# A change to a kernel

A Trainium2 kernel in raw Bass. Each change is traced through the code before it is run; then its result is given, and at the end why.

## The inputs

From the reference program:

~~~python
D_MODEL = 1024
BATCH = 1
SEQ = 256
DEPTH = 2
MEM_LEN = 256
EPS = 1e-6
ROPE_THETA = 10000.0
A_HEADS = D_MODEL // 128
A_HEAD_DIM = 64
A_WIDTH = A_HEADS * A_HEAD_DIM
MOBA_BLOCK = 256
MOBA_TOPK = 3
MOBA_QCHUNK = 32
B_HEADS = D_MODEL // 128
B_NOPE = 64
B_ROPE = 32
B_VDIM = 64
B_Q_LORA = 3 * D_MODEL // 8
B_KV_LORA = D_MODEL // 4
B_WIDTH = B_HEADS * B_VDIM
ATTN_QBLOCK = 128
X_HEADS = 4
X_HEAD_DIM = 128
X_WIDTH = X_HEADS * X_HEAD_DIM
D_FF = ((8 * D_MODEL // 3 + 255) // 256) * 256
IN_WIDTH = 3 * A_WIDTH + B_Q_LORA + B_KV_LORA + B_ROPE + 2 * D_MODEL
kernel_name = "hybrid_moba_mla_gated_trunk"
F32 = jnp.float32
_drawn_inputs = setup_inputs
def setup_inputs(seed: int = 0) -> dict:
    key = jax.random.key(seed)
    ks = jax.random.split(key, 24)
    out_scale = (2 * DEPTH) ** -0.5
    def dense(k, shape, fan_in, scale=1.0):
        return jax.random.normal(k, shape, F32) * (scale * fan_in ** -0.5)
    def gain(k, shape):
        return 1.0 + 0.05 * jax.random.normal(k, shape, F32)
    L = DEPTH
    offsets = jax.random.randint(ks[2], (BATCH,), 0, 1024, dtype=jnp.int32)
    positions = offsets[:, None] + jnp.arange(SEQ, dtype=jnp.int32)[None, :]
    return {
        "x": jax.random.normal(ks[0], (BATCH, SEQ, D_MODEL), F32),
        "mem": jax.random.normal(ks[1], (BATCH, MEM_LEN, D_MODEL), F32),
        "positions": positions,
        "norm_mix": gain(ks[3], (L, D_MODEL)),
        "w_in": dense(ks[4], (L, D_MODEL, IN_WIDTH), D_MODEL),
        "q_lat_norm": gain(ks[5], (L, B_Q_LORA)),
        "w_uq": dense(ks[6], (L, B_Q_LORA, B_HEADS * (B_NOPE + B_ROPE)), B_Q_LORA),
        "kv_lat_norm": gain(ks[7], (L, B_KV_LORA)),
        "w_ukv": dense(ks[8], (L, B_KV_LORA, B_HEADS * (B_NOPE + B_VDIM)), B_KV_LORA),
        "w_branch_a": dense(ks[9], (L, A_WIDTH, D_MODEL), A_WIDTH),
        "w_branch_b": dense(ks[10], (L, B_WIDTH, D_MODEL), B_WIDTH),
        "w_out": dense(ks[11], (L, D_MODEL, D_MODEL), D_MODEL, out_scale),
        "norm_xattn": gain(ks[12], (L, D_MODEL)),
        "norm_mem": gain(ks[13], (L, D_MODEL)),
        "w_xq": dense(ks[14], (L, D_MODEL, X_WIDTH), D_MODEL),
        "w_xkv": dense(ks[15], (L, D_MODEL, 2 * X_WIDTH), D_MODEL),
        "w_xo": dense(ks[16], (L, X_WIDTH, D_MODEL), X_WIDTH, out_scale),
        "norm_ffn": gain(ks[17], (L, D_MODEL)),
        "w_gate_up": dense(ks[18], (L, D_MODEL, 2 * D_FF), D_MODEL),
        "w_down": dense(ks[19], (L, D_FF, D_MODEL), D_FF, out_scale),
        "norm_final": gain(ks[20], (D_MODEL,)),
    }
def setup_inputs(seed=0):
    import zlib
    import numpy as np
    out = dict(_drawn_inputs(seed))
    spreads = {}
    factors = {'norm_mix': 6.069,
     'q_lat_norm': 8.0,
     'kv_lat_norm': 8.0,
     'norm_xattn': 8.0,
     'norm_mem': 8.0}
    for name, (base, spread) in spreads.items():
        noise = np.random.default_rng([zlib.crc32(name.encode()), seed]).standard_normal(out[name].shape)
        drawn = base * np.exp(spread * noise) if base else spread * noise
        out[name] = __import__('jax').numpy.asarray(drawn.astype(out[name].dtype))
    for name, factor in factors.items():
        out[name] = (out[name] * factor).astype(out[name].dtype)
    return out
~~~

## The kernel

This version passes the check below. Parts that the changes do not touch are left out, as marked.

~~~python
from contextlib import ExitStack
import math
import numpy as np
import concourse.bass as bass
from concourse import mybir
F32 = mybir.dt.float32
F32R = mybir.dt.float32r
BF16 = mybir.dt.bfloat16
I32 = mybir.dt.int32
ALU = mybir.AluOpType
ACT = mybir.ActivationFunctionType
AX = mybir.AxisListType
P = 128
D = 1024
T = 256
TT = T // P
DEPTH = 2
DC = D // P
EPS = 1e-6
THETA = 10000.0
HA, DA = 8, 64
HB, NOPE, ROPE, VB = 8, 64, 32, 64
DB = NOPE + ROPE
QL, KL = 384, 256
LAT = QL + KL + ROPE
ZC = (QL + KL) // P
HX, DX = 4, 128
FF = 2816
FS = 256
NSLICE = FF // FS
HEADS = HA + HB
ALL_HEADS = HEADS + HX
SCALE_A = DA ** -0.5
SCALE_B = DB ** -0.5
SCALE_X = DX ** -0.5
MASKED = -1e30
Z_BANK = (6, 7, 0, 1, 2)
SPLIT = 2048
# ... lines 39 to 46 stand in the diff
G_MIX, G_X, G_MEM, G_FFN, G_LAT = 0, DC, 2 * DC, 3 * DC, 4 * DC
GAINS = G_LAT + ZC
# ... lines 49 to 58 left out
def tile_cut(n):
    if n in (T_LAT, T_LAT + 1):
        return 3, LAT
    if n == T_LAT + 2:
        return 2, LAT
    if T_UQ <= n < T_UKV:
        return 3, 384
    if n == T_UKV:
# ... lines 67 to 73 stand in the diff
    return s // 2 if s < HA else s - HA // 2
def last_head(u):
    return 2 * u + 1 if u < HA // 2 else u + HA // 2
class Steps:
    def __init__(self, eng, sem):
        self.eng, self.sem, self.base, self.n = eng, sem, 0, 0
    def start(self, base):
        self.base, self.n = base, 0
    def done(self, ins):
        self.n += 1
# ... lines 84 to 90 stand in the diff
        def sem(name):
            return ctx.enter_context(nc.semaphore(name))
        raw = [sb(f"raw{i}", [P, SPLIT]) for i in range(SLOTS)]
        w_hi = [sb(f"w_hi{i}", [P, SPLIT], F32R) for i in range(SLOTS)]
        w_lo = [sb(f"w_lo{i}", [P, SPLIT], F32R) for i in range(SLOTS)]
        x = sb("x", [P, DC, T])
        h_hi = sb("h_hi", [P, DC, T], F32R)
        h_lo = sb("h_lo", [P, DC, T], F32R)
        mem = sb("mem", [P, DC, T])
        m_hi = sb("m_hi", [P, DC, T], F32R)
# ... lines 101 to 106 stand in the diff
        q_b = sb("q_b", [P, TT, HB, DB])
        k_b = sb("k_b", [P, TT, HB, DB])
# ... lines 109 to 114 left out
        o_hi, o_lo = oz[:, 0, :, :], oz[:, 1, :, :]
        region = sb("region", [P, 16, T])
        flat = region[:, :, :].rearrange("p a b -> p (a b)")
        z = flat[:, 0:TT * LAT].rearrange("p (t n) -> p t n", t=TT)
        z_sq = flat[:, TT * LAT:TT * LAT + TT * (QL + KL)].rearrange("p (t n) -> p t n", t=TT)
        gate = region
# ... lines 121 to 127 stand in the diff
        prob = [sb(f"prob{i}", [P, 3 * P]) for i in range(2)]
        prob_t = [sb(f"prob_t{i}", [P, 3 * P]) for i in range(2)]
# ... lines 130 to 134 left out
        rstd_row = rstd_both[:, 0:T]
        rstd_col = rstd_both[:, T:T + TT]
        mem_rstd = sb("mem_rstd", [P, T + TT])
        mem_row, mem_col = mem_rstd[:, 0:T], mem_rstd[:, T:T + TT]
# ... lines 139 to 145 stand in the diff
        pos_f = sb("pos_f", [P, TT])
        angle, turns, trig = (q_b[:, :, :, :].rearrange("p t h n -> p (t h n)")[:, 192 * i:192 * i + 192]
# ... lines 148 to 152 left out
        ident = sb("ident", [P, P])
        ident_h = sb("ident_h", [P, P], BF16)
        mask = sb("mask", [P, P], BF16)
        mean_of = sb("mean_of", [P, P])
        ps = ctx.enter_context(nc.psum_tensor("ps", [P, 8, 512], F32))
        raw_landed = [sem(f"raw_landed{i}") for i in range(SLOTS)]
        w_hi_done = sem("w_hi_done")
        w_lo_done = sem("w_lo_done")
        tile_used = sem("tile_used")
        x_loaded = sem("x_loaded")
        mem_loaded = sem("mem_loaded")
        const_loaded = sem("const_loaded")
        consts_made = sem("consts_made")
# ... lines 166 to 171 stand in the diff
        gains_ready = sem("gains_ready")
        rope_mul = sem("rope_mul")
        rope_sum = sem("rope_sum")
# ... lines 175 to 198 left out
        o_lo_done = sem("o_lo_done")
# ... lines 200 to 209 left out
        g_scaled = sem("g_scaled")
        g_tanh = sem("g_tanh")
        hidden_gated = sem("hidden_gated")
# ... lines 213 to 227 stand in the diff
        @block.sync
        def _(sp):
# ... lines 230 to 236 left out
            def source(n):
# ... lines 238 to 261 left out
                if n < T_XO:
                    return xkv_v, 4 * (n - T_XV), half
                if n < T_FFN:
# ... lines 265 to 278 stand in the diff
                    sp.wait_ge(w_lo_done, l * TILES + n + 1)
                    load(l, n + SLOTS)
                with sp.Fori(0, LOOPS) as k:
                    for j in range(3):
                        sp.wait_ge(w_lo_done, l * TILES + k * 3 + (T_LOOP - SLOTS + j + 1))
                        slot = (T_LOOP + j) % SLOTS
                        if j == 1:
                            src = down_v[l, :, bass.ds(k * 2 + 2, 2), :]
                            dst = with_slots[slot].rearrange("p (c n) -> p c n", c=2)
                        else:
# ... lines 289 to 304 stand in the diff
        @block.gpsimd
        def _(pool):
            step = Steps(pool, pool_step)
# ... lines 308 to 316 left out
            def add_squares(src, ready, done):
                for p in range(4):
                    ready(p)
                    pair = src[:, 2 * p:2 * p + 2, :].rearrange("p c t -> p (c t)")
                    step.done(nc.gpsimd.tensor_tensor(temp[:, p, :], pair, pair, ALU.mult))
                    if p:
                        last = nc.gpsimd.tensor_tensor(temp[:, 0, :], temp[:, 0, :], temp[:, p, :], ALU.add)
# ... lines 324 to 331 stand in the diff
                add_squares(x, lambda p: pool.wait_ge(x_ready, l * 12 + p + 1), sums_ready)
                for i in range(4):
                    pool.wait_ge(rope_mul, l * 4 + i + 1)
                    out = (q_a, k_a)[i // 2][:, i % 2, :]
# ... lines 336 to 341 stand in the diff
                for t in range(TT):
                    last = nc.gpsimd.tensor_tensor(k_b[:, t, :, NOPE:DB],
                                                   ka[:, t, :].unsqueeze(1).broadcast_to([P, HB, ROPE]),
                                                   kb[:, t, :].unsqueeze(1).broadcast_to([P, HB, ROPE]), ALU.add)
                last.then_inc(kpe_sum, 1)
                for i in range(4):
                    pool.wait_ge(qb_mul, l * 4 + i + 1)
                    half, t = divmod(i, 2)
                    a = temp[:, 1 + i // 2, 256 * (i % 2):256 * (i % 2) + 128].rearrange("p (h n) -> p h n", h=4)
                    b = temp[:, 1 + i // 2, 256 * (i % 2) + 128:256 * (i % 2) + 256]\
# ... lines 352 to 369 stand in the diff
                    act.wait_ge(tile_used, l * TILES + (n - SLOTS + 2))
                elif n == 2:
                    act.wait_ge(tile_used, l * TILES + 1)
# ... lines 373 to 382 stand in the diff
                for c in chunks:
                    if c % 2 == 0:
                        act.wait_ge(x_ready, l * 12 + 4 * norm + c // 2 + 1)
                    nc.scalar.activation(h_hi[:, c, :], x[:, c, :], ACT.Copy,
                                         scale=gain[:, g0 + c:g0 + c + 1]).then_inc(h_hi_done, 1)
# ... lines 388 to 407 left out
            def merge_split(l, p):
                act.wait_ge(merge_ready, l * 4 + p + 1)
                nc.scalar.activation(h_hi[:, 2 * p:2 * p + 2, :], gate[:, 2 * p:2 * p + 2, :],
                                     ACT.Copy).then_inc(merge_hi, 1)
# ... lines 412 to 427 stand in the diff
                                             scale=rstd_col[:, t:t + 1]).then_inc(lat_copied, 1)
                split(l, T_V + 2)
# ... lines 430 to 533 left out
                with act.Fori(0, LOOPS) as k:
                    def loop_split(j):
# ... lines 536 to 538 left out
                        act.wait_ge(tile_used, l * TILES + k * 3 + (n - SLOTS + 2))
                        nc.scalar.activation(w_hi[slot][:, :], raw[slot][:, :], ACT.Copy).then_inc(w_hi_done, 1)
                    hidden_split(l * NSLICE + k + 1)
                    loop_split(0)
# ... lines 543 to 550 stand in the diff
            V = nc.vector
            def split(l, n):
                dve.wait_ge(w_hi_done, l * TILES + n + 1)
                c, m = tile_cut(n % TILES)
                V.tensor_tensor(w_lo[n % SLOTS][:, 0:c * m], raw[n % SLOTS][:, 0:c * m],
                                w_hi[n % SLOTS][:, 0:c * m].bitcast(F32), ALU.subtract).then_inc(w_lo_done, 1)
# ... lines 557 to 571 left out
            dve.wait_ge(act_step, 2)
            for c_t, s_t, f0, m in ((cos_a, sin_a, 0, 32), (cos_b, sin_b, 32, 16)):
                V.tensor_copy(c_t[:, :, 0:m], trig[:, 1, :, f0:f0 + m])
                V.tensor_copy(c_t[:, :, m:2 * m], trig[:, 1, :, f0:f0 + m])
# ... lines 576 to 581 stand in the diff
                n = src.shape[-1]
                v, t = work[:, 0:n], work[:, n:2 * n]
                step.done(V.tensor_scalar(v, src, EPS, None, ALU.add))
                step.done(V.tensor_scalar(y.bitcast(I32), v.bitcast(I32), -0.5, float(0x5F3759DF), ALU.mult, ALU.add))
                for i in range(3):
                    step.done(V.tensor_tensor(t, y, y, ALU.mult))
                    step.done(V.scalar_tensor_tensor(out=t, in0=t, scalar=-0.5, in1=v, op0=ALU.mult, op1=ALU.mult))
                    last = V.scalar_tensor_tensor(out=y, in0=t, scalar=1.5, in1=y, op0=ALU.add, op1=ALU.mult)
                    if i < 2:
# ... lines 591 to 601 stand in the diff
                for c in chunks:
                    dve.wait_ge(h_hi_done, l * 24 + 8 * norm + c + 1)
                    V.scalar_tensor_tensor(out=h_lo[:, c, :], in0=x[:, c, :], scalar=gain[:, g0 + c:g0 + c + 1],
                                           in1=h_hi[:, c, :].bitcast(F32), op0=ALU.mult,
                                           op1=ALU.subtract).then_inc(h_lo_done, 1)
# ... lines 607 to 652 left out
            def add_to_x(pair, b, factor):
                V.scalar_tensor_tensor(out=x[:, 2 * pair:2 * pair + 2, :], in0=banks(b), scalar=factor,
                                       in1=x[:, 2 * pair:2 * pair + 2, :], op0=ALU.mult,
                                       op1=ALU.add).then_inc(x_ready, 1)
# ... lines 657 to 667 left out
            def hidden_scale(b):
                V.tensor_tensor(ff_g, banks(b), wide(rstd_row[:, :], 2), ALU.mult).then_inc(g_scaled, 1)
            def hidden_gate(i):
                dve.wait_ge(g_tanh, i + 1)
# ... lines 672 to 693 stand in the diff
                step.done(last)
                used(l, T_Q + 1)
# ... lines 696 to 701 left out
                rope_a(l, 3)
# ... lines 703 to 708 stand in the diff
                rstd(lat_rstd[:, :, :].rearrange("p t n -> p (t n)"), lat_ms[:, :, :].rearrange("p t n -> p (t n)"),
                     work).then_inc(lat_rstd_ready, 1)
# ... lines 711 to 749 left out
                for s in range(HEADS):
# ... lines 751 to 754 left out
                    if s % 2 == 0:
# ... lines 756 to 762 stand in the diff
                        head_norm(l, s)
                        dve.wait_ge(m_hi_done, l * 8 + g + 1)
                        V.scalar_tensor_tensor(out=m_lo[:, g, :], in0=mem[:, g, :],
                                               scalar=gain[:, G_MEM + g:G_MEM + g + 1],
                                               in1=m_hi[:, g, :].bitcast(F32), op0=ALU.mult,
# ... lines 768 to 773 stand in the diff
                    used(l, T_XK + j)
                    V.tensor_tensor(xk[:, 2 * j:2 * j + 2, :], banks(2 + j), wide(mem_row[:, :], 2),
                                    ALU.mult).then_inc(xk_copied, 1)
# ... lines 777 to 800 left out
                for j, b in enumerate(((4, 5), (6, 7), (0, 1), (2, 3))):
                    used(l, T_OUT + j)
                    add_to_x(j, b, 0.5)
                    if j < 3:
# ... lines 805 to 814 stand in the diff
                    step.done(V.reciprocal(row_inv[j][:, :], row_sum[j][:, :]))
                    for t in range(TT):
                        last = V.tensor_scalar(xp[j][:, t, :], xp[j][:, t, :], row_inv[j][:, t:t + 1], None, ALU.mult)
                    last.then_inc(prob_ready, 1)
# ... lines 819 to 835 left out
                for r in range(2):
                    dve.wait_ge(o_hi_done, l * 10 + 8 + r + 1)
                    V.tensor_tensor(o_lo[:, 2 * r:2 * r + 2, :], banks(4 + r),
                                    o_hi[:, 2 * r:2 * r + 2, :].bitcast(F32), ALU.subtract).then_inc(o_lo_done, 1)
                split(l, T_XO + 2)
                used(l, T_XO)
                add_to_x(0, 6, 1.0)
# ... lines 843 to 862 stand in the diff
                hidden_scale(4)
# ... lines 864 to 867 left out
                with dve.Fori(0, LOOPS) as k:
# ... lines 869 to 877 left out
                    dve.wait_ge(tile_used, l * TILES + k * 3 + (T_LOOP + 2))
                    hidden_scale(4)
# ... lines 880 to 900 stand in the diff
            def cut(n):
                c, m = tile_cut(n)
                hi = w_hi[n % SLOTS][:, 0:c * m].rearrange("p (c n) -> p c n", c=c)
                lo = w_lo[n % SLOTS][:, 0:c * m].rearrange("p (c n) -> p c n", c=c)
                return hi, lo
# ... lines 906 to 919 left out
            def three(out, hi, lo, c, col, ah, al, begin, end, open_bank=False):
                wh, wl = hi[:, c, col:col + P], lo[:, c, col:col + P]
# ... lines 922 to 935 stand in the diff
                for c in range(DC):
# ... lines 937 to 940 left out
            def halves(b):
                return [ps[:, b, 0:T], ps[:, b, T:2 * T]]
            def split_done(l, n):
# ... lines 944 to 958 stand in the diff
                    pe.wait_ge(qb_copied, l * 4 + 4)
# ... lines 960 to 992 left out
            def attend(l, s):
                pe.wait_ge(prob_copied, l * ALL_HEADS + s + 1)
                r = s // 2
                if r >= 2 and s % 2 == 0:
                    pe.wait_ge(o_lo_done, l * 10 + r - 1)
                part = slice(64 * (s % 2), 64 * (s % 2) + 64)
                v = [v_a[:, t, DA * s:DA * s + DA] if s < HA else v_b[:, t, s - HA, :] for t in range(TT)]
                mm(ps[part, r % 2, 0:T], v[0], prob_t[s % 2][:, 0:T], start=True, stop=False)
# ... lines 1001 to 1007 stand in the diff
                    split_done(l, T_Q + i)
                    hi, lo = cut(T_Q + i)
                    for c in range(4):
                        h_ready(l, 0, 4 * i + c)
                        for t in range(TT):
                            ah = h_hi[:, 4 * i + c, t * P:t * P + P]
                            al = h_lo[:, 4 * i + c, t * P:t * P + P]
                            mm(ps[:, 4 + t, :], ah, hi[:, c, :], start=(i + c == 0), stop=False)
# ... lines 1016 to 1033 stand in the diff
                             i == 1).then_inc(tile_used, 1)
                    if i == 0:
                        pe.wait_ge(lat_copied, l * 4 + 4)
                        pe.wait_ge(rope_mul, l * 4 + 4)
# ... lines 1038 to 1089 left out
                for j, bank in enumerate((4, 6, 0, 2)):
                    split_done(l, T_OUT + j)
                    as_chunks_come(T_OUT + j, h_hi, h_lo, [ps[:, bank, 0:T], ps[:, bank + 1, 0:T]],
                                   lambda c: pe.wait_ge(merge_lo, l * 4 + max(2, c // 2 + 1))
                                   if j == 0 and c % 2 == 0 else None).then_inc(tile_used, 1)
                for j, bank in enumerate((4, 6)):
                    split_done(l, T_XQ + j)
# ... lines 1097 to 1104 stand in the diff
                        ins = mm(ps[:, j, t * T:t * T + T], xq[:, j, t * P:t * P + P], xk[:, j, :], start=True,
                                 stop=True)
                    ins.then_inc(scored, 1)
# ... lines 1108 to 1118 left out
                def x_attend(j):
# ... lines 1120 to 1125 left out
                    ins.then_inc(attended, 1)
                x_turn(0)
                for j in range(HX):
# ... lines 1129 to 1155 stand in the diff
                pe.wait_ge(a_lo_done, l * NSLICE + 1)
                down((T_FFN + 3) % SLOTS, first=True).then_inc(tile_used, 1)
                split_done(l, T_FFN + 4)
                by_feature(T_FFN + 4, h_hi, h_lo, halves(5)).then_inc(tile_used, 1)
                with pe.Fori(0, LOOPS) as k:
                    pe.wait_ge(w_lo_done, l * TILES + k * 3 + (T_LOOP + 1))
                    pe.wait_ge(g_scaled, l * NSLICE + k + 2)
                    by_feature(T_LOOP, h_hi, h_lo, halves(4)).then_inc(tile_used, 1)
                    pe.wait_ge(w_lo_done, l * TILES + k * 3 + (T_LOOP + 2))
                    pe.wait_ge(a_lo_done, l * NSLICE + k + 2)
# ... lines 1166 to 1175 stand in the diff
    def columns(g, chunks):
        g = np.asarray(g)
        g = g.reshape(g.shape[:-1] + (chunks, P))
        return np.moveaxis(g, -1, 0)
# ... lines 1180 to 1186 stand in the diff
        "xT": np.asarray(inputs["x"])[0].T, "memT": np.asarray(inputs["mem"])[0].T,
        "positions": np.asarray(inputs["positions"]).reshape(TT, P).T, "freqs": np.tile(freq, (P, 1)), "gains": gains,
# ... lines 1189 to 1191 left out
        arrays[n] = np.asarray(inputs[n])
    arrays = {n: np.ascontiguousarray(a) for n, a in arrays.items()}
# ... lines 1194 to 1200 stand in the diff
~~~

## The check

Each version is built for the chip and then run in the instruction-level simulator with its race detector on. The run must end, and the outputs must be finite and agree with the reference within bounds. A version can fail by a data race, a semaphore race, a deadlock, NaN or inf, wrong values, a read of memory that it has not written, or a refusal by the build. The simulator fills memory that was never written with NaN and refuses most reads of bytes that still belong to an earlier tile. The race detector takes semaphore waits and drains, with what follows from them, as order. Queue order serves between TensorE's matmuls and transposes, except in the row-tile case below; on another engine it does not order a compute instruction's write after an earlier compute instruction's read, whatever the distance. It also counts as data races, when nothing orders them, two engines on one PSUM bank and 32-partition quadrant, reads included; two matmuls from different row tiles of one tiling mode into one bank and quadrant; and two Pool instructions in which different Q7 cores both read or both write the same 16 partitions, the cores being counted from each operand's start partition. A wait on an engine's compute instruction covers its earlier compute instructions. Most reads of SBUF or PSUM bytes last written under another tensor's name are refused, padding included.

## Change 1, to the kernel above

~~~diff
--- before.py
+++ after.py
@@ -39,8 +39,9 @@
 T_Q, T_K, T_LAT, T_V, T_UQ, T_UKV, T_GATE = 0, 2, 4, 7, 9, 11, 12
 T_XK, T_BRANCH, T_OUT, T_XQ, T_XV, T_XO, T_FFN = 20, 22, 26, 30, 32, 34, 36
 T_LOOP = T_FFN + 5
-LOOPS = NSLICE - 2
-T_LAST = T_LOOP + 3 * LOOPS
+LOOPS = NSLICE - 3
+T_END = T_LOOP + 3 * LOOPS
+T_LAST = T_END + 3
 TILES = T_LAST + 1
 SLOTS = 3
 assert TILES % SLOTS == 0 and T_LOOP % SLOTS == 2
@@ -67,7 +68,7 @@
         return 2, 1024
     if n < T_UQ or T_BRANCH <= n < T_OUT or T_XV <= n < T_FFN:
         return 4, 512
-    if n == T_FFN + 3 or n == T_LAST:
+    if n in (T_FFN + 3, T_LAST - 1, T_LAST):
         return 2, D
     return 8, 256
 def turn_of(s):
@@ -84,7 +85,7 @@
         ins.then_inc(self.sem, 1)
         self.eng.wait_ge(self.sem, self.base + self.n)
 def trunk(nc, xT, memT, positions, freqs, gains, w_in, w_uq, w_ukv, w_branch_a, w_branch_b, w_out,
-          w_xq, w_xkv, w_xo, w_gate_up, w_down, outT):
+          w_xq, w_xkv, w_xo, w_gate_up, w_down, out):
     with ExitStack() as ctx:
         def sb(name, shape, dt=F32):
             return ctx.enter_context(nc.sbuf_tensor(name, shape, dt))
@@ -101,6 +102,8 @@
         m_lo = sb("m_lo", [P, DC, T], F32R)
         a_hi = m_hi[:, 0:2, :]
         a_lo = m_lo[:, 0:2, :]
+        a_hi_last = m_hi[:, 2:4, :]
+        a_lo_last = m_lo[:, 2:4, :]
         q_a = sb("q_a", [P, TT, HA * DA])
         k_a = sb("k_a", [P, TT, HA * DA])
         v_a = sb("v_a", [P, TT, HA * DA])
@@ -121,7 +124,8 @@
         xp = [region[:, 2 * j:2 * j + 2, :] for j in range(HX)]
         xpt = [region[:, 8 + 2 * j:10 + 2 * j, :] for j in range(2)]
         ff_g, ff_t, ff_m = (region[:, 2 * j:2 * j + 2, :] for j in range(3))
-        y = region[:, 0:8, :]
+        x_gain = region[:, 0:8, :]
+        y = flat[:, 8 * T:16 * T].rearrange("p (t n) -> p t n", t=TT)
         temp = sb("temp", [P, 4, 512])
         square_sum = sb("square_sum", [P, T])
         qk_t = [sb(f"qk_t{i}", [P, 4 * P]) for i in range(2)]
@@ -139,7 +143,7 @@
         x_scale = sb("x_scale", [P, TT])
         lat_ms = sb("lat_ms", [P, TT, 2])
         lat_rstd = sb("lat_rstd", [P, TT, 2])
-        gain_all = sb("gain_all", [P, DEPTH * GAINS + DC])
+        gain_all = sb("gain_all", [P, (DEPTH + 1) * GAINS])
         gain = sb("gain", [P, GAINS])
         freq = sb("freq", [P, 48])
         pos_i = sb("pos_i", [P, TT], I32)
@@ -166,6 +170,7 @@
         x_ready = sem("x_ready")
         h_hi_done = sem("h_hi_done")
         h_lo_done = sem("h_lo_done")
+        pair_done = sem("pair_done")
         sums_ready = sem("sums_ready")
         stat_done = sem("stat_done")
         rstd_ready = sem("rstd_ready")
@@ -213,15 +218,17 @@
         hidden_ready = sem("hidden_ready")
         a_hi_done = sem("a_hi_done")
         a_lo_done = sem("a_lo_done")
-        final_sums = sem("final_sums")
+        final_squared = sem("final_squared")
+        final_scaled = sem("final_scaled")
+        final_turned = sem("final_turned")
         final_stat = sem("final_stat")
-        y_ready = sem("y_ready")
+        y_ready = [sem("y_ready_act"), sem("y_ready_dve")]
         stored = sem("stored")
         pool_step = sem("pool_step")
         dve_step = sem("dve_step")
         act_step = sem("act_step")
-        DVE_STEPS = 2 + 2 * ALL_HEADS + 4 + 1 + NSLICE + 4 * 10
-        POOL_STEPS = 3 * 7
+        DVE_STEPS = 2 + 2 * ALL_HEADS + 4 + 1 + NSLICE + 5 * 10
+        POOL_STEPS = 4 * 7
         def wide(row, n):
             return row.unsqueeze(1).broadcast_to([P, n, T])
         block = ctx.enter_context(nc.Block())
@@ -265,14 +272,17 @@
                     return xo_v, 0, 512 * (n - T_XO)
                 return {T_FFN: (gu_v, 0, 0), T_FFN + 1: (gu_v, 0, FF), T_FFN + 2: (gu_v, 0, FS),
                         T_FFN + 3: (down_v, 0, 0), T_FFN + 4: (gu_v, 0, FF + FS),
-                        T_LAST: (down_v, 2 * (NSLICE - 1), 0)}[n]
+                        T_END: (gu_v, 0, FS * (NSLICE - 1)), T_END + 1: (gu_v, 0, FF + FS * (NSLICE - 1)),
+                        T_END + 2: (down_v, 2 * (NSLICE - 2), 0), T_LAST: (down_v, 2 * (NSLICE - 1), 0)}[n]
             def load(l, n):
                 w, c0, col = source(n)
                 c, m = tile_cut(n)
                 dst = raw[n % SLOTS][:, 0:c * m].rearrange("p (c n) -> p c n", c=c)
                 sp.dma_start(dst, w[l, :, c0:c0 + c, col:col + m]).then_inc(raw_landed[n % SLOTS], 16)
-            for n in range(SLOTS):
-                load(0, n)
+            load(0, 0)
+            sp.dma_start(x[:, :, :], xT.rearrange("(c p) t -> p c t", p=P)).then_inc(x_loaded, 16)
+            load(0, 1)
+            load(0, 2)
             with_slots = [raw[i][:, :] for i in range(SLOTS)]
             with sp.Fori(0, DEPTH) as l:
                 for n in range(T_LOOP - SLOTS):
@@ -289,16 +299,18 @@
                             src = gu_v[l, :, :, bass.ds(k * FS + (2 * FS + (FF if j else 0)), FS)]
                             dst = with_slots[slot].rearrange("p (c n) -> p c n", c=8)
                         sp.dma_start(dst, src).then_inc(raw_landed[slot], 16)
-                sp.wait_ge(w_lo_done, l * TILES + T_LAST - SLOTS + 1)
-                load(l, T_LAST)
+                for n in range(T_END, TILES):
+                    sp.wait_ge(w_lo_done, l * TILES + n - SLOTS + 1)
+                    load(l, n)
                 following = (l + 1) % DEPTH
                 for n in range(SLOTS):
                     sp.wait_ge(w_lo_done, l * TILES + T_LAST - 1 + n)
                     load(following, n)
             for j in range(4):
-                sp.wait_ge(y_ready, 2 * j + 2)
-                sp.dma_start(outT.rearrange("(c p) t -> p c t", p=P)[:, 2 * j:2 * j + 2, :],
-                             y[:, 2 * j:2 * j + 2, :]).then_inc(stored, 16)
+                t, half = divmod(j, 2)
+                sp.wait_ge(y_ready[half], t + 1)
+                sp.dma_start(out[t * P:t * P + P, 512 * half:512 * half + 512],
+                             y[:, t, 512 * half:512 * half + 512]).then_inc(stored, 16)
             for i in range(SLOTS):
                 sp.wait_ge(raw_landed[i], 16 * (DEPTH * (TILES // SLOTS) + 1))
             sp.wait_ge(stored, 64)
@@ -324,8 +336,8 @@
                         step.done(last)
                 nc.gpsimd.tensor_tensor(square_sum[:, :], temp[:, 0, 0:T], temp[:, 0, T:2 * T],
                                         ALU.add).then_inc(done, 1)
-            add_squares(mem, lambda p: pool.wait_ge(mem_loaded, 16), sums_ready)
-            pool.wait_ge(stat_done, 1)
+            pool.wait_ge(x_loaded, 16)
+            pool.sem_inc(x_ready, 4)
             start = step.n
             with pool.Fori(0, DEPTH) as l:
                 step.start(l * POOL_STEPS + start)
@@ -336,6 +348,9 @@
                     a = temp[:, 2 * (i % 2), :]
                     b = temp[:, 2 * (i % 2) + 1, :]
                     nc.gpsimd.tensor_tensor(out, a, b, ALU.add).then_inc(rope_sum, 1)
+                pool.wait_ge(stat_done, l * 4 + 1)
+                pool.wait_ge(rope_sum, l * 4 + 4)
+                add_squares(mem, lambda p: pool.wait_ge(mem_loaded, 16), sums_ready)
                 pool.wait_ge(kpe_mul, l + 1)
                 ka = temp[:, 0, 0:64].rearrange("p (t n) -> p t n", t=TT)
                 kb = temp[:, 0, 64:128].rearrange("p (t n) -> p t n", t=TT)
@@ -352,18 +367,21 @@
                         .rearrange("p (h n) -> p h n", h=4)
                     nc.gpsimd.tensor_tensor(q_b[:, t, 4 * half:4 * half + 4, NOPE:DB], a, b,
                                             ALU.add).then_inc(qb_sum, 1)
+                for n in range(T_GATE + 2, T_XK + 2):
+                    pool.wait_ge(w_hi_done, l * TILES + n + 1)
+                    pool.wait_ge(w_lo_done, l * TILES + n)
+                    c, m = tile_cut(n)
+                    nc.gpsimd.tensor_tensor(w_lo[n % SLOTS][:, 0:c * m], raw[n % SLOTS][:, 0:c * m],
+                                            w_hi[n % SLOTS][:, 0:c * m].bitcast(F32),
+                                            ALU.subtract).then_inc(w_lo_done, 1)
                 add_squares(x, lambda p: pool.wait_ge(x_ready, l * 12 + 4 + p + 1), sums_ready)
                 add_squares(x, lambda p: pool.wait_ge(x_ready, l * 12 + 8 + p + 1), sums_ready)
             assert step.n == POOL_STEPS, step.n
-            step.start(DEPTH * POOL_STEPS + start)
-            add_squares(x, lambda p: pool.wait_ge(x_ready, DEPTH * 12 + p + 1), final_sums)
         @block.scalar
         def _(act):
-            act.dma_start(x[:, :, :], xT.rearrange("(c p) t -> p c t", p=P)).then_inc(x_loaded, 16)
             act.dma_start(gain_all[:, :], gains).then_inc(const_loaded, 16)
             act.dma_start(freq[:, :], freqs).then_inc(const_loaded, 16)
             act.dma_start(pos_i[:, :], positions).then_inc(const_loaded, 16)
-            act.dma_start(mem[:, :, :], memT.rearrange("(c p) t -> p c t", p=P)).then_inc(mem_loaded, 16)
             def split(l, n):
                 act.wait_ge(raw_landed[n % SLOTS], (l * (TILES // SLOTS) + n // SLOTS + 1) * 16)
                 if n >= SLOTS:
@@ -373,10 +391,11 @@
                 c, m = tile_cut(n % TILES)
                 nc.scalar.activation(w_hi[n % SLOTS][:, 0:c * m], raw[n % SLOTS][:, 0:c * m],
                                      ACT.Copy).then_inc(w_hi_done, 1)
+            act.wait_ge(act_step, 1)
+            nc.scalar.activation(trig[:, :, :, :], angle[:, :, :, :], ACT.Sin).then_inc(act_step, 1)
             split(0, 0)
             split(0, 1)
-            act.wait_ge(act_step, 1)
-            nc.scalar.activation(trig[:, :, :, :], angle[:, :, :, :], ACT.Sin).then_inc(act_step, 1)
+            act.dma_start(mem[:, :, :], memT.rearrange("(c p) t -> p c t", p=P)).then_inc(mem_loaded, 16)
             def used(l, n):
                 act.wait_ge(tile_used, l * TILES + n + 2)
             def h_split(l, norm, chunks, g0):
@@ -412,16 +431,16 @@
             def hidden_tanh(i):
                 act.wait_ge(g_scaled, i + 1)
                 nc.scalar.activation(ff_t, ff_g, ACT.Tanh, scale=0.5).then_inc(g_tanh, 1)
-            def hidden_split(i):
+            def hidden_split(i, dst=a_hi):
                 act.wait_ge(hidden_ready, i + 1)
-                nc.scalar.activation(a_hi, ff_m, ACT.Copy).then_inc(a_hi_done, 1)
+                nc.scalar.activation(dst, ff_m, ACT.Copy).then_inc(a_hi_done, 1)
             with act.Fori(0, DEPTH) as l:
                 act.wait_ge(gains_ready, l + 1)
                 h_split(l, 0, range(DC), G_MIX)
                 for n in range(T_LAT + 3):
                     split(l, n + 2)
                 used(l, T_LAT + 2)
-                act.wait_ge(rstd_ready, l * 3 + 2)
+                act.wait_ge(rstd_ready, l * 4 + 1)
                 for t in range(TT):
                     for i in range(2):
                         nc.scalar.activation(z[:, t, 336 * i:336 * i + 336], ps[:, 2 * t + i, 0:336], ACT.Copy,
@@ -543,8 +562,22 @@
                     hidden_tanh(l * NSLICE + k + 2)
                     loop_split(1)
                     loop_split(2)
-                hidden_split(l * NSLICE + (NSLICE - 1))
+                hidden_split(l * NSLICE + (NSLICE - 2))
+                split(l, T_END + 2)
+                hidden_tanh(l * NSLICE + (NSLICE - 1))
+                split(l, T_END + 3)
+                hidden_split(l * NSLICE + (NSLICE - 1), a_hi_last)
+                split(l, TILES)
                 split(l, TILES + 1)
+            for p in range(4):
+                act.wait_ge(x_ready, DEPTH * 12 + p + 1)
+                nc.scalar.activation(temp[:, p, :].rearrange("p (c t) -> p c t", c=2), x[:, 2 * p:2 * p + 2, :],
+                                     ACT.Square).then_inc(final_squared, 1)
+            act.wait_ge(final_stat, 2)
+            for t in range(TT):
+                act.wait_ge(final_turned, t + 1)
+                nc.scalar.activation(y[:, t, 0:512], ps[:, 4 + 2 * t, :], ACT.Copy,
+                                     scale=rstd_col[:, t:t + 1]).then_inc(y_ready[0], 1)
         @block.vector
         def _(dve):
             step = Steps(dve, dve_step)
@@ -576,6 +609,7 @@
                 V.tensor_scalar(s_t[:, :, 0:m], trig[:, 0, :, f0:f0 + m], -1.0, None, ALU.mult)
                 last = V.tensor_copy(s_t[:, :, m:2 * m], trig[:, 0, :, f0:f0 + m])
             step.done(last)
+            V.tensor_copy(gain[:, :], gain_all[:, 0:GAINS]).then_inc(gains_ready, 1)
             split(0, 0)
             split(0, 1)
             def rstd(y, src, work):
@@ -591,11 +625,6 @@
                         step.done(last)
                 return last
             work = temp[:, 2:4, :].rearrange("p a b -> p (a b)")
-            dve.wait_ge(stat_done, 1)
-            rstd(mem_rstd[:, :], ps[:, 0, 0:T + TT], q_b[:, :, :, :].rearrange("p t h n -> p (t h n)")[:, 768:1536])\
-                .then_inc(rstd_ready, 1)
-            dve.wait_ge(x_loaded, 16)
-            dve.sem_inc(x_ready, 4)
             def used(l, n):
                 dve.wait_ge(tile_used, l * TILES + n + 2)
             def h_split(l, norm, chunks, g0):
@@ -672,22 +701,21 @@
                 step.done(V.scalar_tensor_tensor(out=ff_m, in0=ff_t, scalar=1.0, in1=ff_g, op0=ALU.add,
                                                  op1=ALU.mult))
                 V.tensor_tensor(ff_m, ff_m, wide(rstd_row[:, :], 2), ALU.mult).then_inc(hidden_gated, 1)
-            def hidden_times_up(i):
+            def hidden_times_up(i, hi=a_hi, lo=a_lo):
                 dve.wait_ge(hidden_gated, i + 1)
                 V.tensor_tensor(ff_m, ff_m, banks(5), ALU.mult).then_inc(hidden_ready, 1)
                 dve.wait_ge(a_hi_done, i + 1)
-                V.tensor_tensor(a_lo, ff_m, a_hi.bitcast(F32), ALU.subtract).then_inc(a_lo_done, 1)
+                V.tensor_tensor(lo, ff_m, hi.bitcast(F32), ALU.subtract).then_inc(a_lo_done, 1)
             start = step.n
             with dve.Fori(0, DEPTH) as l:
                 step.start(l * DVE_STEPS + start)
-                V.tensor_copy(gain[:, :], gain_all[:, bass.ds(l * GAINS, GAINS)]).then_inc(gains_ready, 1)
                 dve.wait_ge(gains_ready, l + 1)
                 h_split(l, 0, range(DC), G_MIX)
                 split(l, 2)
                 split(l, 3)
-                dve.wait_ge(stat_done, l * 3 + 2)
+                dve.wait_ge(stat_done, l * 4 + 1)
                 rstd(rstd_both[:, :], ps[:, 0, 0:T + TT], work).then_inc(rstd_ready, 1)
-                dve.wait_ge(rstd_ready, l * 3 + 2)
+                dve.wait_ge(rstd_ready, l * 4 + 1)
                 for t in range(TT):
                     V.tensor_scalar(cos_ar[:, t, :], cos_a[:, t, :], rstd_col[:, t:t + 1], None, ALU.mult)
                     last = V.tensor_scalar(sin_ar[:, t, :], sin_a[:, t, :], rstd_col[:, t:t + 1], None, ALU.mult)
@@ -703,6 +731,9 @@
                 split(l, 6)
                 split(l, 7)
                 split(l, 8)
+                dve.wait_ge(stat_done, l * 4 + 2)
+                rstd(mem_rstd[:, :], ps[:, 4, 0:T + TT], work).then_inc(rstd_ready, 1)
+                dve.wait_ge(rstd_ready, l * 4 + 2)
                 split(l, 9)
                 dve.wait_ge(lat_squared, l * 4 + 4)
                 dve.wait_ge(rope_sum, l * 4 + 4)
@@ -756,7 +787,6 @@
                         if g >= 1:
                             gate_scale(l, g - 1)
                         head_norm(l, s)
-                        split(l, T_GATE + 2 + g)
                         if g >= 1:
                             o_pair(l, g - 1)
                     else:
@@ -768,6 +798,7 @@
                                                op1=ALU.subtract).then_inc(m_lo_done, 1)
                 prob_copy(l, HEADS - 1)
                 gate_scale(l, 7)
+                dve.wait_ge(w_lo_done, l * TILES + T_XK + 2)
                 split(l, T_XK + 2)
                 o_pair(l, HEADS // 2 - 1)
                 for j in range(2):
@@ -805,10 +836,10 @@
                         split(l, T_OUT + 3 + j)
                 h_split(l, 1, range(DC), G_X)
                 split(l, T_XQ + 2)
-                dve.wait_ge(stat_done, l * 3 + 3)
+                dve.wait_ge(stat_done, l * 4 + 3)
                 step.done(rstd(rstd_col, ps[:, 0, T:T + TT], work))
                 V.tensor_scalar(x_scale[:, :], rstd_col[:, :], SCALE_X, None, ALU.mult).then_inc(rstd_ready, 1)
-                dve.wait_ge(rstd_ready, l * 3 + 3)
+                dve.wait_ge(rstd_ready, l * 4 + 3)
                 split(l, T_XQ + 3)
                 def x_norm(j):
                     dve.wait_ge(exp_done, l * ALL_HEADS + HEADS + j + 1)
@@ -843,20 +874,23 @@
                 add_to_x(1, 7, 1.0)
                 split(l, T_XO + 3)
                 h_split(l, 2, range(4), G_FFN)
+                dve.wait_ge(pair_done, l * 4 + 1)
+                add_to_x(2, 0, 1.0)
+                h_split(l, 2, range(4, 6), G_FFN)
                 used(l, T_XO + 1)
-                add_to_x(2, 0, 1.0)
                 add_to_x(3, 1, 1.0)
-                h_split(l, 2, range(4, DC), G_FFN)
+                h_split(l, 2, range(6, DC), G_FFN)
+                dve.wait_ge(h_lo_done, l * 24 + 24)
+                V.tensor_copy(gain[:, :], gain_all[:, bass.ds(l * GAINS + GAINS, GAINS)]).then_inc(gains_ready, 1)
                 split(l, T_FFN + 2)
-                dve.wait_ge(stat_done, l * 3 + 4)
+                dve.wait_ge(stat_done, l * 4 + 4)
                 rstd(rstd_row, ps[:, 4, 0:T], work).then_inc(rstd_ready, 1)
-                dve.wait_ge(rstd_ready, l * 3 + 4)
+                dve.wait_ge(rstd_ready, l * 4 + 4)
                 used(l, T_FFN)
                 hidden_scale((6, 7))
                 hidden_gate(l * NSLICE)
                 split(l, T_FFN + 3)
                 used(l, T_FFN + 1)
-                dve.wait_ge(rstd_ready, l * 3 + 4)
                 hidden_times_up(l * NSLICE)
                 split(l, T_FFN + 4)
                 used(l, T_FFN + 2)
@@ -880,21 +914,36 @@
                     loop_split(1)
                     hidden_gate(l * NSLICE + k + 2)
                     loop_split(2)
-                assert step.n == 1 and done + LOOPS == DVE_STEPS, (step.n, done + LOOPS, DVE_STEPS)
-                used(l, T_LAST - 1)
-                hidden_times_up(l * NSLICE + (NSLICE - 1))
+                assert step.n == 1 and done + LOOPS + 1 == DVE_STEPS, (step.n, done + LOOPS + 1, DVE_STEPS)
+                step.start(l * DVE_STEPS + (start + done + LOOPS))
+                used(l, T_END - 1)
+                hidden_times_up(l * NSLICE + (NSLICE - 2))
+                split(l, T_END + 2)
+                used(l, T_END)
+                hidden_scale(4)
+                split(l, T_END + 3)
+                hidden_gate(l * NSLICE + (NSLICE - 1))
+                used(l, T_END + 1)
+                hidden_times_up(l * NSLICE + (NSLICE - 1), a_hi_last, a_lo_last)
+                split(l, TILES)
                 split(l, TILES + 1)
+                for p in range(3):
+                    dve.wait_ge(pair_done, l * 4 + 2 + p)
+                    add_to_x(p, p, 0.5)
                 used(l, T_LAST)
-                for p in range(4):
-                    add_to_x(p, p, 0.5)
+                add_to_x(3, 3, 0.5)
+            dve.wait_ge(gains_ready, DEPTH + 1)
+            dve.wait_ge(x_ready, (DEPTH + 1) * 12 - 8)
+            for c in range(DC):
+                V.tensor_scalar(x_gain[:, c, :], x[:, c, :], gain[:, c:c + 1], None, ALU.mult).then_inc(final_scaled, 1)
+            step.start(DEPTH * DVE_STEPS + start)
             dve.wait_ge(final_stat, 1)
-            step.start(DEPTH * DVE_STEPS + start)
-            rstd(rstd_row, ps[:, 4, 0:T], work).then_inc(final_stat, 1)
+            rstd(rstd_col, ps[:, 0:2, 0:1].rearrange("p t n -> p (t n)"), work).then_inc(final_stat, 1)
             dve.wait_ge(final_stat, 2)
-            for c in range(DC):
-                V.scalar_tensor_tensor(out=y[:, c, :], in0=x[:, c, :],
-                                       scalar=gain_all[:, DEPTH * GAINS + c:DEPTH * GAINS + c + 1],
-                                       in1=rstd_row[:, :], op0=ALU.mult, op1=ALU.mult).then_inc(y_ready, 1)
+            for t in range(TT):
+                dve.wait_ge(final_turned, t + 1)
+                V.tensor_scalar(y[:, t, 512:1024], ps[:, 5 + 2 * t, :], rstd_col[:, t:t + 1], None,
+                                ALU.mult).then_inc(y_ready[1], 1)
         @block.tensor
         def _(pe):
             mm = nc.tensor.matmul
@@ -922,14 +971,14 @@
                 mm(out, wh, ah, start=begin, stop=False, skip_group_check=open_bank)
                 mm(out, wh, al, start=False, stop=False, skip_group_check=open_bank)
                 return mm(out, wl, ah, start=False, stop=end, skip_group_check=open_bank)
-            def by_feature(n, a_hi, a_lo, outs, before=None):
+            def by_feature(n, a_hi, a_lo, outs, done_half=False):
                 hi, lo = cut(n)
                 chunks = tile_cut(n)[0]
                 for j, out in enumerate(outs):
                     for c in range(chunks):
-                        if before and j == 0:
-                            before(c)
                         ins = three(out, hi, lo, c, P * j, a_hi[:, c, :], a_lo[:, c, :], c == 0, c == chunks - 1)
+                    if done_half and j == 1:
+                        ins.then_inc(pair_done, 1)
                 return ins
             def as_chunks_come(n, a_hi, a_lo, outs, before):
                 hi, lo = cut(n)
@@ -944,15 +993,15 @@
                 pe.wait_ge(w_lo_done, l * TILES + n + 1)
             def h_ready(l, norm, c):
                 pe.wait_ge(h_lo_done, l * 24 + 8 * norm + c + 1)
-            def statistics(sums, value, b, done, row=True, col=True):
-                pe.wait_ge(sums, value)
+            def statistics(value, b, row=True, col=True):
+                pe.wait_ge(sums_ready, value)
                 if row:
                     ins = mm(ps[:, b, 0:T], mean_of[:, :], square_sum[:, :], start=True, stop=True)
                 if col:
                     for t in range(TT):
                         ins = mm(ps[:, b, T + t:T + t + 1], square_sum[:, t * P:t * P + P], mean_of[:, 0:1],
                                  start=True, stop=True)
-                ins.then_inc(done, 1)
+                ins.then_inc(stat_done, 1)
             def turn_head(l, u):
                 if u == 0:
                     pe.wait_ge(rope_sum, l * 4 + 4)
@@ -1001,7 +1050,6 @@
                 mm(ps[part, r % 2, P:T], v[1], prob_t[s % 2][:, T:T + P], start=False,
                    stop=True).then_inc(attended, 1)
             pe.wait_ge(consts_made, 1)
-            statistics(sums_ready, 1, 0, stat_done)
             pe.sem_inc(tile_used, 1)
             with pe.Fori(0, DEPTH) as l:
                 for i in range(2):
@@ -1016,18 +1064,20 @@
                             mm(ps[:, 4 + t, :], ah, lo[:, c, :], start=False, stop=False)
                             ins = mm(ps[:, 4 + t, :], al, hi[:, c, :], start=False, stop=(i == 1 and c == 3))
                     ins.then_inc(tile_used, 1)
-                pe.wait_ge(rstd_ready, l * 3 + 1)
-                statistics(sums_ready, l * 3 + 2, 0, stat_done)
+                statistics(l * 4 + 1, 0)
                 for i in range(2):
                     split_done(l, T_K + i)
                     by_token(T_K + i, h_hi, h_lo, 4 * i, [[(6, 0, 512)], [(7, 0, 512)]], i == 0,
                              i == 1).then_inc(tile_used, 1)
-                pe.wait_ge(rstd_ready, l * 3 + 2)
+                pe.wait_ge(rstd_ready, l * 4 + 1)
                 for i in range(3):
                     split_done(l, T_LAT + i)
+                    if i == 1:
+                        pe.wait_ge(rope_mul, l * 4 + 2)
+                        statistics(l * 4 + 2, 4)
                     by_token(T_LAT + i, h_hi, h_lo, 3 * i, [[(2 * t + j, 336 * j, 336) for j in range(2)]
                                                            for t in range(TT)], i == 0, i == 2).then_inc(tile_used, 1)
-                pe.wait_ge(rope_mul, l * 4 + 2)
+                pe.wait_ge(rstd_ready, l * 4 + 2)
                 for i in range(2):
                     split_done(l, T_V + i)
                     by_token(T_V + i, h_hi, h_lo, 4 * i, [[(4, 0, 512)], [(5, 0, 512)]], i == 0,
@@ -1097,8 +1147,8 @@
                     as_chunks_come(T_XQ + j, h_hi, h_lo, [ps[:, bank, 0:T], ps[:, bank + 1, 0:T]],
                                    lambda c: h_ready(l, 1, c) if j == 0 else None).then_inc(tile_used, 1)
                     if j == 0:
-                        statistics(sums_ready, l * 3 + 3, 0, stat_done, row=False)
-                pe.wait_ge(rstd_ready, l * 3 + 3)
+                        statistics(l * 4 + 3, 0, row=False)
+                pe.wait_ge(rstd_ready, l * 4 + 3)
                 for j in range(HX):
                     pe.wait_ge(xq_copied, l * 2 + j // 2 + 1)
                     for t in range(TT):
@@ -1129,27 +1179,34 @@
                     if j + 1 < HX:
                         x_turn(j + 1)
                     x_attend(j)
-                for i, bank in enumerate((6, 0)):
-                    split_done(l, T_XO + i)
-                    pe.wait_ge(o_lo_done, l * 10 + 10)
-                    by_feature(T_XO + i, o_hi, o_lo, halves(bank) + halves(bank + 1)).then_inc(tile_used, 1)
-                def down(slot, first=False, last=False):
+                split_done(l, T_XO)
+                hi, lo = cut(T_XO)
+                for c in range(HX):
+                    pe.wait_ge(o_lo_done, l * 10 + 9 + c // 2)
+                    for j, o in enumerate(halves(6) + halves(7)):
+                        ins = three(o, hi, lo, c, P * j, o_hi[:, c, :], o_lo[:, c, :], c == 0 and j % 2 == 0,
+                                    c == HX - 1, open_bank=True)
+                ins.then_inc(tile_used, 1)
+                split_done(l, T_XO + 1)
+                by_feature(T_XO + 1, o_hi, o_lo, halves(0) + halves(1), done_half=True).then_inc(tile_used, 1)
+                def down(slot, first=False, last=False, a=(a_hi, a_lo)):
                     hi = w_hi[slot][:, :].rearrange("p (c n) -> p c n", c=2)
                     lo = w_lo[slot][:, :].rearrange("p (c n) -> p c n", c=2)
                     for m in range(DC):
                         for c in range(2):
-                            ins = three(halves(m // 2)[m % 2], hi, lo, c, P * m, a_hi_v[:, c, :], a_lo_v[:, c, :],
+                            ins = three(halves(m // 2)[m % 2], hi, lo, c, P * m, a[0][:, c, :], a[1][:, c, :],
                                         first and c == 0 and m % 2 == 0, last and c == 1, open_bank=True)
+                        if last and m in (1, 3, 5):
+                            ins.then_inc(pair_done, 1)
                     return ins
-                a_hi_v, a_lo_v = a_hi, a_lo
                 split_done(l, T_FFN)
                 h_ready(l, 2, 2)
                 as_chunks_come(T_FFN, h_hi, h_lo, [ps[:, 6, 0:T], ps[:, 7, 0:T]],
                                lambda c: h_ready(l, 2, c)).then_inc(tile_used, 1)
-                statistics(sums_ready, l * 3 + 4, 4, stat_done, col=False)
+                statistics(l * 4 + 4, 4, col=False)
                 split_done(l, T_FFN + 1)
                 by_feature(T_FFN + 1, h_hi, h_lo, halves(5)).then_inc(tile_used, 1)
-                pe.wait_ge(rstd_ready, l * 3 + 4)
+                pe.wait_ge(rstd_ready, l * 4 + 4)
                 split_done(l, T_FFN + 2)
                 by_feature(T_FFN + 2, h_hi, h_lo, halves(4)).then_inc(tile_used, 1)
                 split_done(l, T_FFN + 3)
@@ -1166,10 +1223,30 @@
                     down((T_LOOP + 1) % SLOTS).then_inc(tile_used, 1)
                     pe.wait_ge(w_lo_done, l * TILES + k * 3 + (T_LOOP + 3))
                     by_feature(T_LOOP + 2, h_hi, h_lo, halves(5)).then_inc(tile_used, 1)
+                split_done(l, T_END)
+                pe.wait_ge(g_scaled, l * NSLICE + NSLICE - 1)
+                by_feature(T_END, h_hi, h_lo, halves(4)).then_inc(tile_used, 1)
+                split_done(l, T_END + 1)
+                pe.wait_ge(hidden_ready, l * NSLICE + NSLICE - 1)
+                by_feature(T_END + 1, h_hi, h_lo, halves(5)).then_inc(tile_used, 1)
+                split_done(l, T_END + 2)
+                pe.wait_ge(a_lo_done, l * NSLICE + NSLICE - 1)
+                down((T_END + 2) % SLOTS).then_inc(tile_used, 1)
                 split_done(l, T_LAST)
                 pe.wait_ge(a_lo_done, l * NSLICE + NSLICE)
-                down(T_LAST % SLOTS, last=True).then_inc(tile_used, 1)
-            statistics(final_sums, 1, 4, final_stat, col=False)
+                down(T_LAST % SLOTS, last=True, a=(a_hi_last, a_lo_last)).then_inc(tile_used, 1)
+            for c in range(DC):
+                pe.wait_ge(final_squared, c // 2 + 1)
+                for t in range(TT):
+                    ins = mm(ps[:, t, 0:1], temp[:, c // 2, (c % 2) * T + t * P:(c % 2) * T + t * P + P],
+                             mean_of[:, 0:1], start=(c == 0), stop=(c == DC - 1))
+            ins.then_inc(final_stat, 1)
+            for t in range(TT):
+                for c in range(DC):
+                    pe.wait_ge(final_scaled, c + 1)
+                    ins = nc.tensor.transpose(ps[:, 4 + 2 * t + c // 4, P * (c % 4):P * (c % 4) + P],
+                                              x_gain[:, c, t * P:t * P + P], ident[:, :])
+                ins.then_inc(final_turned, 1)
 def kernel(**inputs):
     import concourse.bacc as bacc
     from concourse.bass_utils import run_bass_kernel_spmd
@@ -1180,7 +1257,8 @@
     per_layer = np.concatenate(
         [columns(inputs[n], c) for n, c in (("norm_mix", DC), ("norm_xattn", DC), ("norm_mem", DC), ("norm_ffn", DC),
                                             ("q_lat_norm", QL // P), ("kv_lat_norm", KL // P))], axis=2)
-    gains = np.concatenate([per_layer.reshape(P, DEPTH * GAINS), columns(inputs["norm_final"], DC)], axis=1)
+    gains = np.concatenate([per_layer.reshape(P, DEPTH * GAINS), columns(inputs["norm_final"], DC),
+                            np.zeros((P, GAINS - DC), np.float32)], axis=1)
     freq = np.concatenate([np.exp(np.float32(-math.log(THETA) * (2.0 / d)) * np.arange(d // 2, dtype=np.float32))
                            for d in (DA, ROPE)]).astype(np.float32)
     arrays = {
@@ -1194,7 +1272,7 @@
     nc = bacc.Bacc("TRN2", target_bir_lowering=False, num_devices=1)
     args = [nc.dram_tensor(n, a.shape, mybir.dt.from_np(a.dtype), kind="ExternalInput").ap()
             for n, a in arrays.items()]
-    out = nc.dram_tensor("outT", (D, T), F32, kind="ExternalOutput").ap()
+    out = nc.dram_tensor("out", (T, D), F32, kind="ExternalOutput").ap()
     trunk(nc, *args, out)
     r = run_bass_kernel_spmd(nc, [arrays], core_ids=[0])
-    return np.ascontiguousarray(r.results[0]["outT"].T)[None]
+    return r.results[0]["out"][None]
~~~

### Trace

1. Hunks in order.
 - Constants: LOOPS 9→8, T_END=65, T_LAST=68, TILES=69. `tile_cut` gives tiles 67 and 68 the cut (2, D).
 - `out` replaces `outT`. `a_hi_last`/`a_lo_last` sit in m_hi/m_lo[2:4]. x_gain and y share `region`. gain_all grows to 3*GAINS.
 - Semaphores: pair_done, final_squared, final_scaled, final_turned, two y_ready. Step totals change.
 - SP: load order, tiles 65..68, output stores.
 - Pool: x_ready increment, mem squares moved into the layer, w_lo for tiles 14..21.
 - ACT: DMA order, Sin first, tail splits, final Square and y half.
 - DVE: gain copy moved, mem rstd in the layer, tail, pairwise add_to_x, final scale.
 - PE: mem statistics in bank 4, T_XO chunk-outer, tail tiles, final statistics in banks 0 and 1, transposes into 4..7.
 - Host: gains padding, output shape.

2. Tile numbering. T_LOOP=41. Trips k=0, 1 and 7 cover tiles 41..43, 44..46 and 62..64, with gate/up slices 2, 3, 9 and down slices 1, 2, 8. Tile 65 is gate slice 10 (column 2560), 66 is up 10, 67 is down 9 (c0=18), 68 is down 10 (c0=20). SP's straight loop ends at load 40, the Fori loads 41..64, then 65..68. The next layer's n=0 waits for w_lo_done 67, that is tile 66, the same slot 0. Counts close.

3. Does Pool share w_lo_done with DVE unordered? Pool at n=14 waits for 14, so DVE's tile 13 is finished; it reaches n=21 one by one. DVE waits for `T_XK + 2`=22 before split 22. Its removed splits were `T_GATE + 2 + g`, 14..21, the same set. The slot is free because w_hi_done n+1 follows ACT's tile_used wait. Ordered.

4. Step sums. Pool has four add_squares of 7, giving 28, and start is 0 if the left-out setup lines make no step. DVE has five rstd of 10 in the layer (main, mem, latent, x, ffn). Gate slices 0 and 1 fall before the loop, 8 in it, 1 after: the printed assert `done + LOOPS + 1` agrees, and the tail base is start+done+8.

5. Mem statistics. Pool's temp writes wait for rope_sum l*4+4, closing its own reads, and stat_done l*4+1, freeing square_sum. PE waits for rope_mul l*4+2 before bank 4 and for rstd_ready l*4+2 before V rewrites banks 4 and 5. Could it block? PE at T_LAT+1 needs rope_mul 4 through Pool; DVE issues rope_a(3) before split 6, and tiles 2 and 3 are already used. DVE's split 8 needs tile 5, whose w_lo precedes it. No cycle. Later DVE uses of `work` come after stat_done l*4+2.

6. x_ready starts at 4 from Pool after x_loaded and gains 12 per layer: 16 after layer 0; in layer 1, 20, 24, 28. ACT and Pool read x behind it, and DVE's h_split follows h_hi_done.

7. Gain copy. The wait on h_lo_done l*24+24 covers DVE's reads and, through h_hi_done, ACT's. At l=1 the slice is 2*GAINS..3*GAINS, within gain_all. gains_ready totals 3, the final wait's value.

8. T_XO. Starts occur only at c=0, j=0 and j=2, one per bank. The j=1 and j=3 columns find clear bits and overwrite, as the Trainium skill's PSUM page states. o_lo_done values 9 and 10 match chunks 0-1 and 2-3. T_XO+1 increments pair_done after bank 0's halves, and DVE reads bank 0 while PE writes bank 1.

9. FFN tail. Does the slice 10 gate overwrite ff_m while DVE's slice 9 a_lo subtraction still reads it? hidden_scale comes after that subtraction and increments g_scaled; ACT's tanh waits for it, and DVE waits for g_tanh, so the read is covered. T_END waits for g_scaled 10 before bank 4; T_END+1 waits for hidden_ready 10 before bank 5. Slice 10 has its own m_hi/m_lo chunks. pair_done after m=1, 3, 5 gives l*4+2..4, matching `2 + p`.

10. Final x_gain. DVE waits for x_ready (3*12-8)=28, all of its additions, before overwriting ff_g, ff_t and ff_m. y is the separate upper half of region, 2×1024 elements. Transposes wait for final_scaled; their banks 4..7 have no pending reader, since DVE's last bank 5 read precedes that increment.

11. Final statistics. At c=0 PE waits only for `final_squared, c // 2 + 1`=1, then issues t=0 into ps[:,0,0:1] and t=1 into ps[:,1,0:1]. ACT's Square for p=0 waits for x_ready 24+1=25. By step 6, 25 is the increment of `add_to_x(0, 0, 0.5)` in layer 1, so bank 0 has been read. Is bank 1's reader finished? That is `add_to_x(1, 1, 0.5)`, which gives 26 and is reached only by final_squared 2, awaited at c=2.

12. Other edges to PE: its preceding waits in the layer are split_done(T_LAST) and a_lo_done, both before any of the closing additions on DVE. pair_done runs from PE to DVE, the wrong direction. final_scaled comes later, before the transposes. ACT's splits 69 and 70 precede its squares and do not await the additions. Nothing orders DVE's read of bank 1, all partitions, before the c=0, t=1 matmul that writes it. DVE usually finishes while PE works on later m, but timing is not order for the detector; the PSUM page also asks for semaphore guards by bank and quadrant.

13. Remaining places. final_stat's second increment follows DVE's wait for the first. DVE's final `work` write follows PE's reads of temp through final_stat 1. ACT reads banks 4 and 6 and DVE 5 and 7, after final_turned. The rearrange of ps[:, 0:2, 0:1] merges an axis of size 1; its handling by the builder is not printed. Early temp users in the left-out setup lines cannot be checked.

14. Weighing: slots, counts and the shared w_lo_done hold. The bank 1 write of the closing statistics against DVE's second add_to_x lacks any semaphore path on every schedule. The forecast is a reported data race in PSUM near the kernel's end.

Verdict before the run: it fails with a data race (chance of passing: 10 in 100).

### Result

The version failed with a data race.

~~~text
PsumBankConflict: PSUM bank conflict (core 0): PE WRITE(ps) and the earlier DVE READ(ps) both use PSUM bank 1, partitions 0-31, and nothing orders them: the earlier instruction is DVE instruction #888 and engine PE is only synchronized with DVE instructions through #887.
Prior Instruction I-2731 : DVE TensorScalarPtr wait:S[pair_done]>=R[DVE_tmp_1802] out=[dt.float32@x_set+512:[[2048, 128], [1, 512]]] in=[dt.float32@ps_set+512:[[4096, 128], [1, 512]], 0.5, dt.float32@x_set+512:[[2048, 128], [1, 512]]] op0=AluOpType.mult reverse0=False op1=AluOpType.add reverse1=False apply_transpose=False is_tensor_scalar_addr=False is_scalar_tensor_tensor=True is_tensor_tensor_scan=False negate_second_output=False  update:S[x_ready]++1
Current Instruction I-5539 :  PE Matmult out=[dt.float32@ps_set+512:[[4096, 128], [1, 1]]] in=[dt.float32@mean_of_set:[[128, 128], [1, 1]], dt.float32@temp_set+128:[[2048, 128], [1, 128]]] start_tensor_calc=True stop_tensor_calc=False tile_size=(128, 128) tile_position=(0, 0) 
Prior Instruction Traceback:
  File
~~~

## Trying a fix

Steps 11 and 12 found it: DVE #888 is `add_to_x(1, 1, 0.5)` (`x_set+512`, bank 1), and PE's order reaches only #887. The traceback is cut. PE needs `final_squared` 2 before its first bank 1 matmul; requiring 2 from `c == 0` keeps the accumulation order.

~~~diff
--- before.py
+++ after.py
@@ -1237,5 +1237,5 @@
                 down(T_LAST % SLOTS, last=True, a=(a_hi_last, a_lo_last)).then_inc(tile_used, 1)
             for c in range(DC):
-                pe.wait_ge(final_squared, c // 2 + 1)
+                pe.wait_ge(final_squared, max(2, c // 2 + 1))
                 for t in range(TT):
                     ins = mm(ps[:, t, 0:1], temp[:, c // 2, (c % 2) * T + t * P:(c % 2) * T + t * P + P],
~~~

`final_squared` 2 follows ACT's wait for `x_ready` 26, which includes the second closing addition, so both statistics banks have been read before PE writes them. No cycle arises: that addition needs `pair_done` from `m` equal to 3, issued earlier on PE. No count changes. The remaining risk is a hidden fault in the final transposes, scaling or stores; their printed waits and banks appear consistent. Chance of passing: 90 in 100.

The patched version passed the check.

The run confirms that PE's first bank 1 write now follows the second closing addition, and that the outputs agree with the reference; the patched version was not run on a chip. The patch cures the fault. It orders a little more than bank 1 needs: the four matmuls of `c` equal to 0 and 1 now wait for ACT's second square, while the first bank 1 write needs only the second addition, `x_ready` 26, and the `c == 0`, `t == 0` matmul, which writes bank 0, needs neither. Token-major statistics, transposes and stores stay. The printed code shows no other place to mend.

## Why change 1 failed

Two engines on one PSUM bank and quadrant must be ordered, reads included: the check states this, and so does the Trainium skill's PSUM page. Before the change, the closing matmul wrote bank 4, which the closing additions do not read, and it waited for `final_sums`, which Pool raised only after `x_ready` had covered all four closing additions. On a chip an overlap raises PSUM_COLLISION with wrong data, and a matmul ahead of the read would corrupt column 0; whether they overlap there was not run.

The trace in hindsight. Steps 11 and 12 decided it, with the exact pair that the message names. Step 4's "start is 0" for Pool rests on left-out setup lines. Step 13 left open the rearranged `ps[:, 0:2, 0:1]` operand; the patched version keeps it and passed, so the builder accepts it and its values agree with the reference. The other closed places, such as the shared `w_lo_done` and the tail slots, are unchanged in the patched version, which supports them in the simulator.

To carry over. When a wait is narrowed, for instance from a whole tensor to a pair, or an instruction moves to another PSUM bank, list every bank and quadrant that the instructions behind the wait touch, and check that some chain of waits orders each of them against every other engine's access to that bank and quadrant, reads included.
